# A change to a kernel

A Trainium2 kernel in raw Bass. Each change is traced through the code before it is run; then its result is given, and at the end why.

## The inputs

From the reference program:

~~~python
D_MODEL = 1024
BATCH = 1
SEQ = 512
DEPTH = 1
SSD_EXPAND = 2
D_INNER = SSD_EXPAND * D_MODEL
SSD_HEAD_DIM = 64
SSD_HEADS = D_INNER // SSD_HEAD_DIM
SSD_GROUPS = 8
SSD_STATE = 128
SSD_CONV = 5
SSD_CHUNK = 128
CONV_DIM = D_INNER + 2 * SSD_GROUPS * SSD_STATE
ATTN_HEAD_DIM = 64
ATTN_Q_HEADS = D_MODEL // ATTN_HEAD_DIM
ATTN_KV_HEADS = 4
ATTN_WIDTH = ATTN_Q_HEADS * ATTN_HEAD_DIM
KV_WIDTH = ATTN_KV_HEADS * ATTN_HEAD_DIM
WINDOW = 128
BLOCK = 128
N_BUCKETS = 32
MAX_DISTANCE = 128
D_FF = 4 * D_MODEL
EPS = 1e-6
IN_SPLITS = (D_INNER, CONV_DIM, 2 * SSD_HEADS, ATTN_WIDTH, KV_WIDTH, KV_WIDTH, 2 * D_MODEL)
N_IN = sum(IN_SPLITS)
N_MEM = 256
MIX_WIDTH = D_MODEL
M_HEADS = 4
M_WIDTH = MIX_WIDTH // 2
M_DV = M_WIDTH // M_HEADS
M_DK = M_DV // 2
CONV_K = 4
CHUNK = 64
F_BIAS_LO = 3.0
F_BIAS_HI = 6.0
A_HEADS = 4
A_DV = 128
A_WIDTH = A_HEADS * A_DV
Q_LORA = 256
KV_LORA = 128
NOPE_DIM = 128
ROPE_DIM = 64
A_QK = NOPE_DIM + ROPE_DIM
ROPE_THETA = 10000.0
X_HEADS = 4
def setup_inputs(seed=0):
    out = dict(first_inputs(seed))
    for name, value in second_inputs(seed + 1).items():
        if name != "x":
            out[name + "_2"] = value
    return out
def setup_inputs(seed=0):
    import zlib
    import numpy as np
    out = dict(_drawn_inputs(seed))
    spreads = {}
    factors = {'d_skip': 2.787,
     'attn_sink': 8.0,
     'norm_mix_g_2': 4.614,
     'conv_b_2': 7.895,
     'b_igate_2': 64.0,
     'm_out_g_2': 8.0,
     'cq_norm_g_2': 8.0,
     'ckv_norm_g_2': 6.325,
     'qk_norm_q_2': 8.0,
     'qk_norm_k_2': 8.0,
     'a_out_g_2': 7.409,
     'norm_x_g_2': 8.0,
     'norm_mem_g_2': 8.0,
     'xq_norm_g_2': 8.0,
     'xk_norm_g_2': 8.0,
     'norm_ffn_g_2': 4.51}
    for name, (base, spread) in spreads.items():
        noise = np.random.default_rng([zlib.crc32(name.encode()), seed]).standard_normal(out[name].shape)
        drawn = base * np.exp(spread * noise) if base else spread * noise
        out[name] = __import__('jax').numpy.asarray(drawn.astype(out[name].dtype))
    for name, factor in factors.items():
        out[name] = (out[name] * factor).astype(out[name].dtype)
    return out
~~~

## The kernel

This version passes the check below. Parts that the changes do not touch are left out, as marked.

~~~python
from contextlib import ExitStack
import numpy as np
import concourse.bass as bass
from concourse import mybir
F32 = mybir.dt.float32
F32R = mybir.dt.float32r
I32 = mybir.dt.int32
ALU = mybir.AluOpType
ACT = mybir.ActivationFunctionType
AX = mybir.AxisListType
P = 128
S = 512
# ... lines 13 to 30 left out
M_HEADS, M_DV, M_DK = 4, 128, 64
# ... lines 32 to 34 left out
A_QK = NOPE + ROPE
# ... lines 36 to 38 left out
def build_program(nc, io, out):
    ctx = ExitStack()
    with ctx:
        def sb(name, shape, dt=F32):
# ... lines 43 to 70 left out
        lstat = sb("latent_stats", [P, 64])
        small = sb("small", [P, 128])
# ... lines 73 to 156 left out
        def cols_act(act, first, last, bank):
# ... lines 158 to 161 left out
            act.drain().then_inc(cols_ready, 1)
# ... lines 163 to 271 left out
        def stage_end(eng, name):
            n = stage_at.get(name, 0) + 1
            stage_at[name] = n
            eng.drain().then_inc(stage_done, 1)
# ... lines 276 to 329 left out
        def pe_panel_tokens(pe, L, i, j0, X, only=None, width=None):
# ... lines 331 to 361 left out
        def preload(act, func):
            if preloads["n"]:
                act.wait_ge(warmed, preloads["n"])
            preloads["n"] += 1
            act.activation(warm[:], one[:], func).then_inc(warmed, 1)
# ... lines 367 to 382 left out
        def act_to_features(act, dst, d0, nb, gain, tiles, ring=banks[4:8], first=0):
            for b in range(first, nb):
# ... lines 385 to 387 left out
                scale = gain(b) if gain else 1.0
                act.activation(dst[0][:, d0 + b, 0:tiles * P], ring[b % len(ring)][:, 0:tiles * P], ACT.Copy,
                               scale=scale).then_inc(tp_hi, 1)
        def dve_to_features(dve, dst, d0, nb, gain, tiles, ring=banks[4:8], first=0):
            for b in range(first, nb):
# ... lines 393 to 396 left out
                hi = dst[0][:, d0 + b, 0:tiles * P].bitcast(F32)
                lo = dst[1][:, d0 + b, 0:tiles * P]
                if gain:
                    ins = dve.scalar_tensor_tensor(lo, src, gain(b), hi, ALU.mult, ALU.subtract)
                else:
                    ins = dve.tensor_tensor(lo, src, hi, ALU.subtract)
# ... lines 403 to 406 left out
        ss, var, rstd = small[:, 0:16], small[:, 16:32], small[:, 32:48]
        def act_row_stats(act, pieces, n, landed=None):
            c = rs_n["act"]
            rs_n["act"] += 1
            for i, (src, scratch) in enumerate(pieces):
                if landed:
                    act.wait_ge(landed[i], 16)
                act.activation(scratch, src, ACT.Square, accum_out=ss[:, i:i + 1])
            act.drain().then_inc(rs_sum, 1)
            act.wait_ge(rs_var, c + 1)
            act.activation(rstd[:, 0:n], var[:, 0:n], ACT.Sqrt).then_inc(rs_sqrt, 1)
        def dve_row_stats(dve, n, width, per=1):
# ... lines 419 to 421 left out
            src = ss[:, 0:n]
            if per > 1:
                dve_link(dve.tensor_reduce(var[:, 0:n], ss[:, 0:n * per].rearrange("p (n k) -> p n k", k=per), AX.X, ALU.add))
# ... lines 425 to 427 left out
            dve_link(dve.reciprocal(rstd[:, 0:n], rstd[:, 0:n]))
# ... lines 429 to 431 left out
        eps_col = small[:, 64:65]
        nx_sq, nx_acc, nx_sum, nx_root, nx_hi, nx_lo, nx_add = (sem(f"nx_{k}") for k in ("sq", "acc", "sum", "root", "hi", "lo", "add"))
# ... lines 434 to 439 left out
        nx_n = {k: 0 for k in ("sq", "acc", "sum", "root", "rooted", "hd")}
        def square_act(act, src):
            k = nx_n["sq"]
            nx_n["sq"] += 1
# ... lines 444 to 471 left out
        def root_act(act):
            nx_n["root"] += 1
            act.wait_ge(nx_sum, nx_n["root"])
            act.activation(nstat, banks[4][:, 0:T], ACT.Sqrt, scale=1.0 / D, bias=eps_col).then_inc(nx_root, 1)
        def root_dve(dve):
            nx_n["rooted"] += 1
            dve.wait_ge(nx_root, nx_n["rooted"])
            dve.reciprocal(nstat, nstat).then_inc(nx_inverse, 1)
            row_dve(dve)
        def square_root_dve(dve):
            dve.wait_ge(nx_sum, nx_n["acc"] // DB)
            dve_link(dve.tensor_scalar(nstat, banks[4][:, 0:T], 1.0 / D, EPS, ALU.mult, ALU.add))
            dve.reciprocal(nstat, nstat).then_inc(nx_inverse, 1)
# ... lines 485 to 489 left out
        def unscaled_act(act, gain, ready, dst=h_x, slow=False):
            for b in range(DB):
                act.wait_ge(*ready(b))
                act.activation(dst[0][:, b, :], xT[:, b, :], ACT.Copy, scale=colv(gain, b)).then_inc(nx_hi, 1)
# ... lines 494 to 500 left out
            else:
                nx_n["root"] += 1
# ... lines 503 to 551 left out
        def start_act(act):
            preload(act, ACT.Sqrt)
            act_row_stats(act, [(XIN[:, t, :], XSQUARE[:, t, :]) for t in range(T)], T, x_landed)
        def start_scale_act(act):
            act.wait_ge(x_rstd, 1)
            for t in range(2, T):
                act.activation(XIN[:, t, :], XIN[:, t, :], ACT.Copy, scale=rstd[:, t:t + 1]).then_inc(x_scaled, 1)
        def start_dve(dve):
            dve_row_stats(dve, T, D)
            dve.drain().then_inc(x_rstd, 1)
            for t in range(2):
                dve.tensor_scalar(XIN[:, t, :], XIN[:, t, :], rstd[:, t:t + 1], None, ALU.mult).then_inc(x_scaled, 1)
# ... lines 564 to 616 left out
        def dt_stage_act(act):
            act.wait_ge(acc_ready, L_dt.b0 + 1)
            act.activation(dtT[0:64, :], acc(L_dt, 0, 0, 64), ACT.Copy).then_inc(acc_free, 1)
            act.activation(tmps[7][:, 0:64], colv("a_log", 0, 64), ACT.Exp).then_inc(dt_act, 1)
            act.wait_ge(dt_dve, 1)
            act.activation(tmps[2], tmps[1], ACT.Exp).then_inc(dt_act, 1)
# ... lines 623 to 625 left out
            act.activation(OUTD, banks[5][:, 0:256], ACT.Exp).then_inc(dt_act, 1)
            act.activation(STW, banks[5][:, 256:512], ACT.Exp).then_inc(dt_act, 1)
            total = banks[6][:, 0:256].rearrange("p (c d h) -> p c d h", c=T, d=2)
            act.activation(CHD[:, 1:3, 0, :], total[:, 1:3, 0, :], ACT.Exp)
            for n in (1, 2):
                act.activation(CHD[:, n, 1, :], total[:, chunk_of(1, n), 1, :], ACT.Exp)
            act.drain().then_inc(dt_act, 1)
        def softplus_tail(dve, e, u, lnu, d1, m, out_lp):
# ... lines 634 to 636 left out
            dve_link(dve.reciprocal(d1, d1))
# ... lines 638 to 640 left out
        def dt_stage_dve(dve):
# ... lines 642 to 644 left out
            bias = colv("dt_bias", 0, 64).unsqueeze(1).broadcast_to([P, T, 64])
            dve_link(dve.tensor_tensor(v.rearrange(c_h, c=T), banks[4][:, 0:256].rearrange(c_h, c=T), bias, ALU.add))
# ... lines 647 to 703 left out
        def conv_center_act(act, g, b):
# ... lines 705 to 707 left out
            act.activation(PB[g % 2][:, b, :], acc(L, j), ACT.Identity, scale=colv(f"conv_w{CONV // 2}", cb),
                           bias=colv("conv_b", cb)).then_inc(conv_raw, 1)
        def conv_column(g, b):
            return (16 + g, 24 + g, 2 * g, 2 * g + 1)[b]
        def conv_dve(dve, g, b):
# ... lines 713 to 717 left out
            for k in others:
                s = k - mid
                lo, hi = max(0, -s), S - max(0, s)
                ins = dve.scalar_tensor_tensor(dst[:, lo:hi], src[:, lo + s:hi + s], colv(f"conv_w{k}", conv_column(g, b)), dst[:, lo:hi],
# ... lines 722 to 823 left out
        def chunk_act(act, g, c):
# ... lines 825 to 828 left out
            act.activation(EX, banks[4][:], ACT.Exp).then_inc(df_exp, 1)
# ... lines 830 to 885 left out
        gn_sum, gn_mean, gn_sqrt, gn_root = (sem(f"gn_{k}") for k in ("sum", "mean", "sqrt", "root"))
        def gnorm_act(act, g):
            act.wait_ge(y_done, 4 * g + 4)
            y, scratch = XTOK[g % 2], ZTOK[g % 2]
            for t in range(T):
                act.activation(scratch[:, t, :], y[:, t, :], ACT.Square, accum_out=ss[:, t:t + 1])
            act.drain().then_inc(gn_sum, 1)
            act.wait_ge(gn_mean, g + 1)
            act.activation(rstd[:, 0:T], var[:, 0:T], ACT.Sqrt).then_inc(gn_sqrt, 1)
            preload(act, ACT.Exp if g + 1 < GROUPS else ACT.Sigmoid)
            act.wait_ge(gn_root, g + 1)
            for t in range(T):
                ins = act.activation(y[:, t, :], y[:, t, :], ACT.Copy, scale=rstd[:, t:t + 1])
            ins.then_inc(rs_x, 1)
        def gnorm_dve(dve, g):
            dve.wait_ge(gn_sum, g + 1)
            dve.tensor_scalar(var[:, 0:T], ss[:, 0:T], 1.0 / 256, EPS, ALU.mult, ALU.add).then_inc(gn_mean, 1)
            dve.wait_ge(gn_sqrt, g + 1)
            dve.reciprocal(rstd[:, 0:T], rstd[:, 0:T]).then_inc(gn_root, 1)
# ... lines 905 to 911 left out
        def gate_act(act, L, b, dst, c0):
            act.wait_ge(acc_ready, L.b0 + b + 1)
            act.activation(dst, acc(L, b), ACT.Sigmoid, bias=colv("b_gate", c0 + b)).then_inc(acc_free, 1)
# ... lines 915 to 954 left out
        def ssd_stage_act(act):
# ... lines 956 to 961 left out
            for g in range(GROUPS):
# ... lines 963 to 967 left out
                preload(act, ACT.Sqrt if g else ACT.Exp)
                if g:
                    gnorm_act(act, g - 1)
                for c in range(T):
# ... lines 972 to 986 left out
                    if c + 1 < T:
                        preload(act, ACT.Exp)
            gate_act(act, L_gate_ssd, 5, SSD_GATE[5], 0)
            preload(act, ACT.Sqrt)
# ... lines 991 to 1028 left out
        def ssd_out_act(act):
# ... lines 1030 to 1032 left out
            for b in range(DB):
                act.wait_ge(mt_ready, b + 1)
                act.activation(MEMT[:, b, :], banks[4 + b % 4][:, 0:N_MEM], ACT.Copy, scale=colv("norm_mem", b)).then_inc(mt_read, 1)
            act.wait_ge(mt_read, DB)
            act.dma_start(mem_dram.ap(), xa[:, 0:2048]).then_inc(mem_saved, 16)
        def ssd_out_dve(dve):
            dve.wait_ge(load_done, 16 * 3)
            dve_row_stats(dve, 2, D)
            for t in range(2):
                ins = dve.tensor_scalar(MEMS[:, t, :], MEM[:, t, :], rstd[:, t:t + 1], None, ALU.mult)
# ... lines 1043 to 1049 left out
        at_s, at_m, at_p, at_t, at_c, at_o, at_out = (sem(f"at_{k}") for k in ("s", "m", "p", "t", "c", "o", "out"))
# ... lines 1051 to 1055 left out
        def at_step(hooks, u):
            for do in (hooks or {}).get(u, ()):
                do()
        def attn_pe(pe, units, mem, hooks=None):
# ... lines 1060 to 1071 left out
            def turn(u):
# ... lines 1073 to 1093 left out
            for u in range(len(units) + 4):
                at_step(hooks, u)
                if u < len(units):
                    scores(u)
                if 3 <= u < len(units) + 3:
                    turn(u - 3)
                if u >= 4:
                    weigh(u - 4)
        def attn_act(act, units, mem, hooks=None):
            n0 = at_base["act"]
            at_base["act"] += len(units)
            def probs(u):
# ... lines 1106 to 1110 left out
                act.activation(L, L, ACT.Exp, scale=-1.0, bias=stat[:, s:s + 1], accum_out=stat[:, s + 1:s + 2]).then_inc(at_p, 1)
# ... lines 1112 to 1118 left out
            for u in range(len(units) + 3):
                at_step(hooks, u)
# ... lines 1121 to 1124 left out
        def attn_dve(dve, units, mem, hooks=None):
            n0 = at_base["dve"]
            at_base["dve"] += len(units)
            def logits(u):
# ... lines 1129 to 1139 left out
                dve.tensor_tensor_reduce(L, score_bank[n % 2][:, 0:w["n"]], w["bias"], -w["scale"], w["low"], ALU.add, ALU.min,
                                         stat[:, s:s + 1]).then_inc(at_m, 1)
            def result(u):
# ... lines 1143 to 1146 left out
                dve_link(dve.reciprocal(stat[:, s + 3:s + 4], stat[:, s + 1:s + 2]))
# ... lines 1148 to 1154 left out
            for u in range(len(units) + 4):
                at_step(hooks, u)
# ... lines 1157 to 1167 left out
        def bias_act(act):
            act.wait_ge(br_ready, 1)
            act.activation(bias_row[0:16, :], banks[7][0:16, :], ACT.Copy, scale=8.0).then_inc(br_done, 1)
# ... lines 1171 to 1188 left out
        def window_units():
            units = []
            for g in range(KV_HEADS):
                for r in range(REP):
                    h = g * REP + r
                    for n in range(T):
                        k0, k1 = max(0, n - 1) * P, min(T, n + 2) * P
                        j0 = k0 - (n - 1) * P
                        units.append(dict(
                            q=[(QS[g % 2][:, r, n * P:(n + 1) * P], KS[g % 2][:, part, k0:k1]) for part in range(2)],
                            n=k1 - k0, bias=BIAS[:, r, j0:j0 + k1 - k0], scale=HD ** -0.5, low=colv("neg_sink", h), sink=colv("neg_sink", h),
# ... lines 1200 to 1212 left out
        def window_pe(pe):
# ... lines 1214 to 1216 left out
            hooks = {}
            def parts(u, L, b=0):
                for n in range(DB // PART):
                    hooks[u + n] = [lambda n=n: pe_panel(pe, L, 0, 0, h_x, only=b, ks=range(n * PART, (n + 1) * PART))]
            for g in range(1, KV_HEADS):
# ... lines 1222 to 1226 left out
                hooks[u + AT_V].append(lambda g=g: window_v_pe(pe, g))
            for u, b in GATE_TAIL:
                parts(u, L_gate_attn[b])
            attn_pe(pe, window_units(), WMEM, hooks)
# ... lines 1231 to 1269 left out
        def window_act(act):
# ... lines 1271 to 1277 left out
            hooks = {}
            def hook(u, f, *args):
                hooks.setdefault(u, []).append(lambda: f(act, *args))
# ... lines 1281 to 1291 left out
            attn_act(act, window_units(), WMEM, hooks)
# ... lines 1293 to 1295 left out
        def window_dve(dve):
# ... lines 1297 to 1300 left out
            hooks = {}
            for g in range(1, KV_HEADS):
                u = UNITS * (g - 1) + 1
                for b in range(2):
                    hooks[u + AT_Q + (b + 1) * DB // PART] = [lambda g=g, b=b: window_q_dve(dve, g, b)]
                hooks[u + AT_KV + DB // PART] = [lambda g=g: window_k_dve(dve, g)]
            attn_dve(dve, window_units(), WMEM, hooks)
# ... lines 1308 to 1331 left out
        def mix_act(act):
# ... lines 1333 to 1341 left out
            preload(act, ACT.Sqrt)
# ... lines 1343 to 1385 left out
        def mlp_act(act, k):
            for half in range(2):
# ... lines 1388 to 1404 left out
                if half == 1 and k == 0:
                    preload(act, ACT.Sqrt)
# ... lines 1407 to 1460 left out
        HEAD_INVERSE = [stat[:, 8 + 4 * i:12 + 4 * i] for i in range(2)]
# ... lines 1462 to 1479 left out
        SQUARES = [a_free_hi[:, 3, :], a_free_hi[:, 12, :]]
# ... lines 1481 to 1488 left out
        ml = {k: sem("ms_" + k) for k in ("gates", "rows", "conv", "uc", "qk", "act", "dve", "pe", "arg", "exp", "w", "num", "out", "sq", "inverse", "bc", "head", "ss", "root")}
        lt = {k: sem("lt_" + k) for k in ("ang", "sin", "table", "ss", "root", "inverse", "low", "kr", "red", "qn", "k", "kn", "turn", "kept")}
        la = {k: sem("la_" + k) for k in ("sq", "sum", "root", "inverse", "row", "out")}
        SUM_BANK, ROW_RING = banks[4], banks[5:8]
        def rope_tables_dve(dve):
# ... lines 1494 to 1514 left out
            dve.drain().then_inc(lt["ang"], 1)
        def rope_tables_act(act):
            act.wait_ge(lt["ang"], 1)
            k, c = A(2176, 128), A(2304, 128)
            for dst, src, sign in ((SINM, k, -1.0), (SINP, k, 1.0), (COS, c, 1.0)):
                act.activation(dst.rearrange("p t f -> p (t f)"), src, ACT.Sin, scale=sign).then_inc(lt["sin"], 1)
# ... lines 1521 to 1583 left out
        def gate_rows_dve(dve):
# ... lines 1585 to 1592 left out
            dve.drain().then_inc(ml["dve"], 1)
        def gates_act(act):
            r2, e, u, lnu = GATE_PARTS[0:4]
            act.wait_ge(ml["dve"], 1)
            act.activation(e, r2, ACT.Exp).then_inc(ml["act"], 1)
            act.wait_ge(ml["dve"], 2)
            act.activation(lnu, u, ACT.Ln).then_inc(ml["act"], 1)
        def tokens_act(act, L, i, dst, func=ACT.Copy, width=None, only=None):
            width = width or L.w
            for j in range(T // 2):
# ... lines 1603 to 1605 left out
                for t in range(2):
# ... lines 1607 to 1611 left out
                    ins = act.activation(out_, src, func, scale=nstat[:, row:row + 1])
# ... lines 1613 to 1617 left out
        def low_rank_squares_act(act):
            act.wait_ge(acc_free, L_low.b0 + 2)
            unused = flat(a_free_hi, 4, 4)
            for c, n, src in ((0, 256, CQT), (4, 128, CKT[:, :, 0:128]), (8, 64, CKT[:, :, 128:192])):
                for t in range(T):
                    w = 128 * (c + t)
                    act.activation(unused[:, w:w + n] if c else a_free_lo[:, 4 + t, 0:n], src[:, t, :], ACT.Square, accum_out=lstat[:, c + t:c + t + 1])
            act.drain().then_inc(lt["ss"], 1)
            act.wait_ge(lt["ss"], 1)
            for c, n in ((0, 256), (4, 128), (8, 64)):
                ins = act.activation(lstat[:, c:c + T], lstat[:, c:c + T], ACT.Sqrt, scale=1.0 / n, bias=eps_col)
            ins.then_inc(lt["root"], 1)
        def low_rank_scale_act(act):
            act.wait_ge(lt["inverse"], 1)
            for t in range(T):
                act.activation(CQT[:, t, :], CQT[:, t, :], ACT.Copy, scale=lstat[:, t:t + 1])
            for t in range(T):
                ins = act.activation(CKT[:, t, 0:128], CKT[:, t, 0:128], ACT.Copy, scale=lstat[:, 4 + t:5 + t])
            ins.then_inc(lt["low"], 1)
        def low_rank_dve(dve):
            dve.wait_ge(lt["root"], 1)
            dve.reciprocal(lstat[:, 0:12], lstat[:, 0:12]).then_inc(lt["inverse"], 1)
            dve.wait_ge(lt["inverse"], 1)
            dve_link(dve.tensor_tensor(KX, CKT[:, :, 128:192], lstat[:, 8:12].unsqueeze(2).broadcast_to([P, T, ROPE]), ALU.mult))
# ... lines 1642 to 1651 left out
        def q_root_act(act, t):
            act.wait_ge(lt["red"], 2 * t + 2)
            c = 12 + 8 * t
            act.activation(lstat[:, c:c + 4], lstat[:, c:c + 4], ACT.Sqrt, scale=1.0 / NOPE, bias=eps_col)
            act.activation(lstat[:, c + 4:c + 8], lstat[:, c + 4:c + 8], ACT.Sqrt, scale=1.0 / ROPE, bias=eps_col).then_inc(lt["root"], 1)
        def q_sums_dve(dve, i):
# ... lines 1658 to 1660 left out
            sq = SQUARES[i % 2][:, 0:384].rearrange("p (h f) -> p h f", h=2)
            dve.tensor_reduce(lstat[:, c:c + 2], sq[:, :, 0:NOPE], AX.X, ALU.add)
            dve.tensor_reduce(lstat[:, c + 4:c + 6], sq[:, :, NOPE:A_QK], AX.X, ALU.add).then_inc(lt["red"], 1)
        def q_norm_dve(dve, t):
            c = 12 + 8 * t
            q = QT[t].rearrange("p (h f) -> p h f", h=A_HEADS)
            dve.wait_ge(lt["root"], t + 2)
            dve_link(dve.reciprocal(lstat[:, c:c + 8], lstat[:, c:c + 8]))
            dve.tensor_tensor(q[:, :, 0:NOPE], q[:, :, 0:NOPE], lstat[:, c:c + 4].unsqueeze(2).broadcast_to([P, A_HEADS, NOPE]), ALU.mult)
            dve_link(dve.tensor_tensor(TURNED[0], q[:, :, NOPE:A_QK], lstat[:, c + 4:c + 8].unsqueeze(2).broadcast_to([P, A_HEADS, ROPE]), ALU.mult))
# ... lines 1671 to 1682 left out
        def k_sums_dve(dve, i):
# ... lines 1684 to 1686 left out
            dve.tensor_reduce(lstat[:, c:c + 2], K_SQUARES[i % 4], AX.X, ALU.add).then_inc(lt["red"], 1)
        def k_root_act(act):
            act.wait_ge(lt["red"], 4 * T)
            act.activation(lstat[:, 44:60], lstat[:, 44:60], ACT.Sqrt, scale=1.0 / NOPE, bias=eps_col).then_inc(lt["root"], 1)
        def k_norm_dve(dve):
            dve.wait_ge(lt["root"], T + 2)
            dve_link(dve.reciprocal(lstat[:, 44:60], lstat[:, 44:60]))
            for t in range(T):
                k = KT[t].rearrange("p (h f) -> p h f", h=A_HEADS)
                r = lstat[:, 44 + 4 * t:48 + 4 * t].unsqueeze(2).broadcast_to([P, A_HEADS, NOPE])
# ... lines 1697 to 1699 left out
        def turn_pe(pe, f):
# ... lines 1701 to 1715 left out
            mm.then_inc(lt["turn"], 1)
        def turned_act(act, f):
            act.wait_ge(lt["turn"], f + 1)
# ... lines 1719 to 1722 left out
            else:
                dst, gain, t = (QN, "qn", f) if f < 4 else (KN, "kn", f - 6)
                act.activation(dst[:, :, t * P:(t + 1) * P], bank[:].rearrange("p (h f) -> p h f", h=A_HEADS), ACT.Copy,
                               scale=colv(gain)).then_inc(lt["kept"], 1)
# ... lines 1727 to 1812 left out
        def mlstm_num_pe(pe, h):
            for bj in range(T):
                u = 4 * h + bj
                pe.wait_ge(ml["w"], u + 1)
                if h:
                    pe.wait_ge(ml["sq"], u - 3)
                for bs in range(bj + 1):
                    c = EOFF[bs] + (bj - bs) * P
                    mm = pe.matmul(NUM[bj][:, 0:129], EWS[h % 2][:, c:c + P], VM[:, bs, h + 1, :], start=(bs == 0), stop=(bs == bj))
                mm.then_inc(ml["num"], 1)
        def mlstm_bc_pe(pe, h):
            if h:
                pe.wait_ge(ml["exp"], 4 * h)
            else:
                pe.wait_ge(lt["kept"], 4)
            pe.matmul(banks[7][:], ident[0:4, h:h + 1].broadcast_to([4, P]), ROW[1], start=True, stop=True).then_inc(ml["bc"], 1)
        def mlstm_arg_dve(dve, h):
            dve.wait_ge(ml["bc"], h + 1)
            blocks = "p (t f) -> p t f"
            dve.tensor_tensor(MDIAG[h % 2].rearrange(blocks, t=T), banks[7][:].rearrange(blocks, t=T),
                              MMASK.unsqueeze(1).broadcast_to([P, T, P]), ALU.add).then_inc(ml["arg"], 1)
        def mlstm_exp_act(act, h):
            act.wait_ge(ml["arg"], h + 1)
            if h >= 2:
                act.wait_ge(ml["num"], 4 * (h - 1))
            for bs in range(T):
                c, n, g = EOFF[bs], S - bs * P, GCOL[:, bs, h:h + 1]
                ins = act.activation(EWS[h % 2][:, c:c + P], MDIAG[h % 2][:, bs * P:(bs + 1) * P], ACT.Exp, bias=g)
                if n > P:
                    ins = act.activation(EWS[h % 2][:, c + P:c + n], banks[7][:, (bs + 1) * P:S], ACT.Exp, bias=g)
                ins.then_inc(ml["exp"], 1)
        def mlstm_act(act):
            conv_act2(act, 0)
            cq_act(act, 0)
            conv_act2(act, 1)
            cq_act(act, 1)
            split_high_act(act, L_low)
            conv_act2(act, 2)
            gates_in_act(act)
            split_high_act(act, L_v, 0)
            ckv_act(act, 0)
            conv_act2(act, 3)
            gates_act(act)
            ckv_act(act, 1)
            low_rank_squares_act(act)
            for h in range(M_HEADS):
                act.wait_ge(acc_ready, L_low.b0 + T // 2 + h + 1)
                p0 = 64 * (h % 2)
                act.activation(QM[p0:p0 + 64, h // 2, :], acc(L_low, T // 2 + h, 0, 64), ACT.Copy)
                act.activation(KM[p0:p0 + 64, h // 2, :], acc(L_low, T // 2 + h, 64, P), ACT.Copy).then_inc(acc_free, 1)
            split_high_act(act, L_v, 1)
            low_rank_scale_act(act)
            for i in range(2):
                for j in range(2):
                    if i and j:
                        act_to_features(act, a_x, 8, 2, lambda b: colv("cq", b), T, banks[4:6])
                        act_to_features(act, a_x, 10, 1, lambda b: colv("ckv"), T, banks[6:7])
                        act.wait_ge(lt["kr"], 2)
                        act.activation(KR, banks[7][:], ACT.Copy)
                    tokens_act(act, L_v, i, lambda t: VM[:, t, 2 * i + 1:2 * i + 3, 0:128], only=j)
                if i == 0:
                    act.wait_ge(ml["dve"], 4)
                    act.activation(ROW[2], ROW[3], ACT.Exp, scale=-1.0).then_inc(ml["act"], 1)
            split_high_act(act, L_gate_m[0])
            for i in range(2 * T):
                q_block_act(act, i)
                if i == 0:
                    act.wait_ge(ml["pe"], 1)
                    act.activation(GCOL, banks[6][:, 0:16].rearrange("p (t h) -> p t h", t=T), ACT.Copy)
                    act.activation(NCOL, banks[6][:, 16:32].rearrange("p (t h) -> p t h", t=T), ACT.Copy).then_inc(ml["act"], 1)
                if i >= 3 and i % 2:
                    q_root_act(act, (i - 3) // 2)
            q_root_act(act, T - 1)
            tokens_act(act, L_gate_m[0], 0, lambda t: OM[:, t, 0:256], ACT.Sigmoid)
            split_high_act(act, L_gate_m[1])
            for i in range(2 * T):
                k_block_act(act, i)
            for f in range(6):
                turned_act(act, f)
            k_root_act(act)
            tokens_act(act, L_gate_m[1], 0, lambda t: OM[:, t, 256:512], ACT.Sigmoid, only=0)
            preload(act, ACT.Exp)
            mlstm_exp_act(act, 0)
            tokens_act(act, L_gate_m[1], 0, lambda t: OM[:, t, 256:512], ACT.Sigmoid, only=1)
            preload(act, ACT.Exp)
            for f in range(6, 10):
                turned_act(act, f)
# ... lines 1900 to 1915 stand in the diff
            conv_dve2(dve)
            gates_dve(dve)
            gate_rows_dve(dve)
            low_rank_dve(dve)
            dve_to_features(dve, a_x, 8, 2, lambda b: colv("cq", b), T, banks[4:6])
            dve_to_features(dve, a_x, 10, 1, lambda b: colv("ckv"), T, banks[6:7])
            for i in range(2 * T):
                q_sums_dve(dve, i)
                if i >= 3 and i % 2:
                    q_norm_dve(dve, (i - 3) // 2)
            q_norm_dve(dve, T - 1)
            for i in range(2 * T):
                k_sums_dve(dve, i)
            k_norm_dve(dve)
            dve_link(dve.tensor_scalar(MMASK, m_gt[:].bitcast(F32), NEG, None, ALU.mult))
            mlstm_arg_dve(dve, 0)
            for h in range(M_HEADS):
                for bs in range(T):
                    u = 4 * h + bs
                    n = S - bs * P
                    E = EWS[h % 2][:, EOFF[bs]:EOFF[bs] + n]
                    dve.wait_ge(ml["exp"], u + 1)
                    dve.wait_ge(ml["qk"], u + 1)
                    dve.scalar_tensor_tensor(E, QK_RING[u % 3][:, 0:n], M_DK ** -0.5, E, ALU.mult, ALU.mult).then_inc(ml["w"], 1)
                if h:
                    mlstm_out_dve(dve, h - 1)
                if h + 1 < M_HEADS:
                    mlstm_arg_dve(dve, h + 1)
            mlstm_out_dve(dve, M_HEADS - 1)
        def mlstm_out_dve(dve, h):
            total, size, inverse = stat[:, 0:4], stat[:, 4:8], HEAD_INVERSE[h % 2]
            dve.wait_ge(ml["num"], 4 * h + T)
            for bj in range(T):
                ins = dve.tensor_copy(total[:, bj:bj + 1], NUM[bj][:, 128:129])
            dve_link(ins)
            dve_link(dve.scalar_tensor_tensor(size, total, -1.0, total, ALU.mult, ALU.max))
            dve_link(dve.tensor_tensor(size, size, NCOL[:, :, h], ALU.max))
            if h >= 2:
                dve.wait_ge(ml["sq"], 4 * (h - 1))
            dve_link(dve.reciprocal(inverse, size))
# ... lines 1956 to 1961 stand in the diff
            sl = slice(h * P, (h + 1) * P)
            for bj in range(T):
                ins = act.activation(OM[:, bj, sl], OM[:, bj, sl], ACT.Copy, scale=rstd[:, 4 * h + bj:4 * h + bj + 1])
            ins.then_inc(ml["head"], 1)
        def latent_units():
            units = []
            for h in range(A_HEADS):
                rows = slice(64 * (h % 2), 64 * (h % 2) + 64)
                for n in range(T):
                    nk = (n + 1) * P
                    sl = slice(n * P, (n + 1) * P)
                    units.append(dict(q=[(QN[:, h, sl], KN[:, h, 0:nk]), (QR[rows, h // 2, sl], KR[rows, 0:nk])], n=nk,
                                      bias=cmask[:, (3 - n) * P:S], scale=A_QK ** -0.5, low=3e38, sink=None, loaded=None,
# ... lines 1975 to 1981 stand in the diff
            attn_pe(pe, latent_units(), AMEM, hooks)
            pe.wait_ge(tp_free, first + 4)
            for b in range(4):
                pe_panel(pe, L_out2, b // 2, b // 2, a_x, only=b % 2, ks=range(0, 4))
            pe.wait_ge(rs_x, rsx_n["pe"] + 1)
            rsx_n["pe"] += 1
            pe_to_features(pe, OA, T, 4)
        def latent_act(act):
# ... lines 1990 to 1996 stand in the diff
            attn_act(act, latent_units(), AMEM, hooks)
            act_row_stats_heads(act)
            act_to_features(act, a_x, 4, 4, lambda b: colv("a_out", b), T)
# ... lines 2000 to 2007 stand in the diff
            heads_norm_dve(dve, OA, 1.0 / A_DV)
            dve_to_features(dve, a_x, 4, 4, lambda b: colv("a_out", b), T)
        def act_row_stats_heads(act):
            c = rs_n["act"]
            rs_n["act"] += 1
            act.drain().then_inc(rs_sum, 1)
            act.wait_ge(rs_var, c + 1)
            act.activation(rstd[:, 0:16], var[:, 0:16], ACT.Sqrt).then_inc(rs_sqrt, 1)
        def heads_norm_dve(dve, o_, inv_width):
            rs_n["dve"] += 1
            c = rs_n["dve"]
            dve.drain()
            dve.tensor_scalar(var[:, 0:16], ss[:, 0:16], inv_width, EPS, ALU.mult, ALU.add).then_inc(rs_var, 1)
            dve.wait_ge(rs_sqrt, c)
            dve_link(dve.reciprocal(rstd[:, 0:16], rstd[:, 0:16]))
            for h in range(4):
                for t in range(T):
                    hs = o_[:, t, h * P:(h + 1) * P]
                    ins = dve.tensor_scalar(hs, hs, rstd[:, 4 * h + t:4 * h + t + 1], None, ALU.mult)
            ins.then_inc(rs_x, 1)
        def memory_pool(pool):
            memory = MEMB.rearrange("p (b s) -> p b s", b=DB)
            pool.wait_ge(mem_loaded, 16)
            pool.wait_ge(acc_ready, L_gate_m[1].b0 + 2)
            parts = [slice(2 * i, 2 * i + 2) for i in range(4)]
            for k in parts:
                pool.tensor_tensor(h_hi[:, k, 0:N_MEM], memory[:, k], one[:].unsqueeze(2).broadcast_to([P, 2, N_MEM]), ALU.mult).then_inc(mem_hi, 1)
            for i, k in enumerate(parts):
                pool.wait_ge(mem_hi, i + 1)
                ins = pool.tensor_tensor(h_lo[:, k, 0:N_MEM], memory[:, k], h_hi[:, k, 0:N_MEM].bitcast(F32), ALU.subtract)
            ins.then_inc(mem_lo, 1)
        def sums_pe(pe, col, squares, p0=0, tiles=T):
            for t in range(tiles):
                for i, sq in enumerate(squares):
                    mm = pe.matmul(SUM_BANK[:, col + t:col + t + 1], sq[p0:P, t * P:(t + 1) * P], one[p0:P, :],
                                   start=(i == 0), stop=(i == len(squares) - 1))
            mm.then_inc(la["sum"], 1)
        def rows_pe(pe, n, tiles=T):
            pe.wait_ge(la["inverse"], 1)
            if n >= 3:
                pe.wait_ge(la["out"], n - 2)
            col = CROSS_ITEMS[n][0]
            for t in range(tiles):
                mm = pe.matmul(ROW_RING[n % 3][:, t * P:(t + 1) * P], lstat[:, col + t:col + t + 1].broadcast_to([P, P]), ident[:],
                               start=True, stop=True)
            mm.then_inc(la["row"], 1)
        def scale_dve(dve, n, outs, p0=0, tiles=T):
            dve.wait_ge(la["row"], n + 1)
            for rows, gain in outs:
                ins = dve.scalar_tensor_tensor(rows, rows, gain, ROW_RING[n % 3][p0:P, 0:tiles * P], ALU.mult, ALU.mult)
            ins.then_inc(la["out"], 1)
        XO = A(0, 2048).rearrange("p (t f) -> p t f", t=T)
        XVT = A(2048, 1024).rearrange("p (h s) -> p h s", h=4)
        XK = A(4096, 1024).rearrange("p (h s) -> p h s", h=4)
        XV = A(5120, 1024).rearrange("p (t f) -> p t f", t=2)
        XQ = A(6144, 2048).rearrange("p (h s) -> p h s", h=4)
        SQX = A(8192, 2048).rearrange("p (i s) -> p i s", i=4)
        XMEM = unit_memory(8192, N_MEM)
        xa_v, xa_vt, xa_q = sem("xa_v"), sem("xa_vt"), sem("xa_q")
        X_TILES = N_MEM // P
        CROSS_ITEMS = [(X_TILES * h, X_TILES) for h in range(X_HEADS)] + [(X_TILES * X_HEADS + T * h, T) for h in range(X_HEADS)]
        cross_cols = (X_TILES + T) * X_HEADS
        def cross_units():
            return [dict(q=[(XQ[:, h, n * P:(n + 1) * P], XK[:, h, :])], n=N_MEM, bias=cmask[:, 0:N_MEM], scale=X_HD ** -0.5, low=3e38,
                         sink=None, loaded=None, v=[XV[:, kb, h * P:(h + 1) * P] for kb in range(X_TILES)], out=XO[:, n, h * P:(h + 1) * P])
                    for h in range(X_HEADS) for n in range(T)]
        def cross_pe(pe):
            for b in range(4):
                pe_panel(pe, L_out2, b // 2, b // 2, a_x, only=b % 2, ks=range(4, DB), ready=counted(tp_free, tp_n["pe"] - 4 - 4))
            for i in range(2, L_out2.n):
                pe_panel(pe, L_out2, i, i, a_x)
            pe.wait_ge(mem_lo, 1)
            for i in range(L_kvx.n):
                pe_panel(pe, L_kvx, i, i, h_x, ntok=N_MEM)
                if i == 0:
                    root_sum_pe(pe)
                if i == 1:
                    root_row_pe(pe)
            pe_panel_rows(pe, L_qx, 0, a_upper_x, normed("norm_x"))
            pe_panel(pe, L_qx, 1, 1, a_upper_x)
            for h in range(X_HEADS):
                pe.wait_ge(la["sq"], h + 1)
# ... lines 2090 to 2097 left out
            for h in range(X_HEADS):
                pe.wait_ge(la["sq"], X_HEADS + h + 1)
# ... lines 2100 to 2111 left out
        def cross_act(act):
            preload(act, ACT.Sqrt)
# ... lines 2114 to 2116 left out
            act.wait_ge(nx_inverse, nx_n["root"])
            for h in range(X_HEADS):
                act.activation(SQX[:, h, 0:N_MEM], XK[:, h, :], ACT.Square).then_inc(la["sq"], 1)
            for h in range(X_HEADS):
                act.wait_ge(acc_free, L_qx.b0 + h + 1)
                act.wait_ge(la["sum"], h + 1)
                act.activation(SQX[:, h, :], XQ[:, h, :], ACT.Square).then_inc(la["sq"], 1)
# ... lines 2124 to 2128 left out
            act.activation(lstat[:, 0:cross_cols], SUM_BANK[:, 0:cross_cols], ACT.Sqrt, scale=1.0 / X_HD, bias=eps_col).then_inc(la["root"], 1)
            preload(act, ACT.Exp)
            attn_act(act, cross_units(), XMEM)
            act_to_features(act, a_x, 0, 4, None, T)
        def cross_dve(dve):
# ... lines 2134 to 2138 left out
            dve.wait_ge(la["root"], 1)
            dve.reciprocal(lstat[:, 0:cross_cols], lstat[:, 0:cross_cols]).then_inc(la["inverse"], 1)
# ... lines 2141 to 2143 left out
            dve.drain().then_inc(xa_q, 1)
# ... lines 2145 to 2186 left out
        def _(pool):
            for t, value in ((ident[:], 0.0), (m_le[:], 1.0), (m_ge[:], 1.0), (GT, 1.0), (LT, 1.0), (one[:], 1.0), (cmask[:], 0.0)):
                pool.memset(t, value).then_inc(const_made, 1)
            pool.memset(eps_col, EPS).then_inc(const_made, 1)
# ... lines 2191 to 2356 left out
~~~

## The check

Each version is built for the chip and then run in the instruction-level simulator with its race detector on. The run must end, and the outputs must be finite and agree with the reference within bounds. A version can fail by a data race, a semaphore race, a deadlock, NaN or inf, wrong values, a read of memory that it has not written, or a refusal by the build. The simulator fills memory that was never written with NaN and refuses most reads of bytes that still belong to an earlier tile.

## Change 1, to the kernel above

~~~diff
--- before.py
+++ after.py
@@ -1900,16 +1900,11 @@
             for h in range(M_HEADS):
                 if h + 1 < M_HEADS:
                     mlstm_exp_act(act, h + 1)
-                else:
-                    preload(act, ACT.Sqrt)
                 for bj in range(T):
                     u = 4 * h + bj
                     act.wait_ge(ml["out"], u + 1)
                     act.activation(a_free_hi[:, h, bj * P:(bj + 1) * P], NUM[bj][:, 0:128], ACT.Square, scale=HEAD_INVERSE[h % 2][:, bj:bj + 1],
                                    accum_out=ss[:, u:u + 1]).then_inc(ml["sq"], 1)
-            act.drain().then_inc(ml["ss"], 1)
-            act.wait_ge(ml["ss"], 1)
-            act.activation(rstd[:, 0:16], ss[:, 0:16], ACT.Sqrt, scale=1.0 / M_DV, bias=eps_col).then_inc(ml["root"], 1)
         def mlstm_dve(dve):
             ones_v = VM[:, :, :, 128:129]
             dve.memset(ones_v, 1.0)
@@ -1956,6 +1951,14 @@
             for bj in range(T):
                 gated = OM[:, bj, h * P:(h + 1) * P]
                 dve.scalar_tensor_tensor(gated, NUM[bj][:, 0:128], inverse[:, bj:bj + 1], gated, ALU.mult, ALU.mult).then_inc(ml["out"], 1)
+        def heads_root_act(act):
+            act.drain().then_inc(ml["ss"], 1)
+            act.wait_ge(ml["ss"], 1)
+            act.activation(rstd[:, 0:16], ss[:, 0:16], ACT.Sqrt, scale=1.0 / M_DV, bias=eps_col).then_inc(ml["root"], 1)
+            preload(act, ACT.Exp)
+        def heads_root_dve(dve):
+            dve.wait_ge(ml["root"], 1)
+            dve.reciprocal(rstd[:, 0:16], rstd[:, 0:16]).then_inc(ml["inverse"], 1)
         def heads_scale_act(act, h):
             if h == 0:
                 act.wait_ge(ml["inverse"], 1)
@@ -1975,7 +1978,7 @@
                                       v=[VL[:, h, kb, :] for kb in range(n + 1)], out=OA[:, n, h * P:(h + 1) * P],
                                       square=(a_free_hi[:, 15, 0:P], ss[:, 4 * h + n:4 * h + n + 1])))
             return units
-        HEAD_AT = {"scale": 2, "turn": 4, "hi": 5, "lo": 6}
+        HEAD_AT = {"scale": 5, "turn": 7, "hi": 8, "lo": 9}
         def latent_pe(pe):
             first = tp_n["pe"]
             hooks = {HEAD_AT["turn"] + h: [lambda h=h: pe_to_features(pe, OM, T, h + 1, OM_RING, counted(ml["head"], 0), first=h)] for h in range(4)}
@@ -1990,7 +1993,7 @@
             act.dma_start(MEMB, mem_dram.ap()).then_inc(mem_loaded, 16)
             preload(act, ACT.Exp)
             gain = gain_of("m_out")
-            hooks = {}
+            hooks = {HEAD_AT["scale"] - 1: [lambda: heads_root_act(act)]}
             for h in range(4):
                 hooks.setdefault(HEAD_AT["scale"] + h, []).append(lambda h=h: heads_scale_act(act, h))
                 hooks.setdefault(HEAD_AT["hi"] + h, []).append(lambda h=h: act_to_features(act, a_x, 0, h + 1, gain, T, OM_RING, first=h))
@@ -2000,8 +2003,7 @@
         def latent_dve(dve):
             gain = gain_of("m_out")
             hooks = {}
-            dve.wait_ge(ml["root"], 1)
-            dve.reciprocal(rstd[:, 0:16], rstd[:, 0:16]).then_inc(ml["inverse"], 1)
+            hooks[HEAD_AT["scale"]] = [lambda: heads_root_dve(dve)]
             for h in range(4):
                 hooks.setdefault(HEAD_AT["lo"] + h, []).append(lambda h=h: dve_to_features(dve, a_x, 0, h + 1, gain, T, OM_RING, first=h))
             attn_dve(dve, latent_units(), AMEM, hooks)
~~~

### Trace

1. Hunks in order.
 - `mlstm_act` loses `preload(act, ACT.Sqrt)`, the drain on `ml["ss"]`, and the Sqrt from `ss[:, 0:16]` into `rstd[:, 0:16]` that increments `ml["root"]`.
 - New `heads_root_act` holds those three instructions plus an Exp preload. New `heads_root_dve` holds the `ml["root"]` wait and the reciprocal.
 - `HEAD_AT` goes from 2/4/5/6 to 5/7/8/9.
 - `latent_act` hooks the root at step 4.
 - `latent_dve` loses its opening wait and reciprocal, and hooks them at step 5.

2. Operands: the Sqrt reads SBUF `ss`, with `bias=eps_col` and a float scale, and writes SBUF `rstd`. These are the same operands as before and legal on the Scalar engine. The removed preload only warms a table. The Trainium skill (ScalarE: Activation LUTs) says a load is placed before each activation that needs one, so Sqrt without a preload remains correct.

3. Does the Sqrt still see all 16 mLSTM sums? ACT writes `ss[:, u:u + 1]` for u=0, 7 and 15 in `mlstm_act`. Later, on the same engine, `act.drain().then_inc(ml["ss"], 1)` and `act.wait_ge(ml["ss"], 1)` precede the read. The producer side is ordered.

4. Can the hooks wait on each other for ever? ACT step 4 needs only its own drain and earlier warmups. DVE step 5 waits for `ml["root"]` at 1, raised by ACT step 4. ACT step 5 runs `heads_scale_act` for h=0 and waits for `ml["inverse"]` at 1, raised by DVE step 5. DVE step 4 handles old units whose inputs come from ACT steps up to 3. PE head transposes start at step 7, after ACT's scales from 5. No cycle appears in the printed lines.

5. Who else writes `ss` while the root is delayed? `latent_units` gives each unit `square=(a_free_hi[:, 15, 0:P], ss[:, 4 * h + n:4 * h + n + 1])`. Unit 0 (h=0, n=0) targets `ss[:, 0:1]`, unit 1 `ss[:, 1:2]`, and unit 15 `ss[:, 15:16]`. These are exactly the columns the moved Sqrt reads. The scratch, block 15 of `a_free_hi`, is apart from the mLSTM blocks 0 to 3.

6. Which engine writes those columns? The body of `result` is partly left out. However, `heads_norm_dve` reads `ss[:, 0:16]` after only `dve.drain()`, with no wait on `rs_sum`, while `act_row_stats_heads` only drains. A drain of DVE covers DVE's own writes, so in a passing kernel the sums come from DVE. That places the square in `result(u)`.

7. At which step does DVE reach `result(0)`? `attn_dve` runs `range(len(units) + 4)`, or 20 trips for 16 units, matching a lag of 4. PE's `if u >= 4: weigh(u - 4)` produces its input at step 4. So `result(0)` is at DVE step 4, `result(1)` at step 5 and `result(15)` at step 19. The hook with the `ml["root"]` wait is at step 5, after `result(0)` was issued.

8. Does a dependency chain put `result(0)` after ACT's step 4 hook anyway? Its data comes from `weigh(0)`. `attn_act` runs `range(len(units) + 3)`, which fits a last lag of 3: unit 0's turned probabilities are kept at ACT step 3, before the step 4 hook. In front of `weigh(0)`, PE issues `scores(4)` and `turn(1)`. `score_bank[n % 2]` ties `scores(4)` to DVE's reading of unit 2, and `turn(1)` needs `probs(1)`. None of these needs ACT step 4 or later. The PE head hooks begin at 7. The copy bodies are left out, so this lag is inferred from the loop bounds.

9. Before the change, `latent_dve` opened with `dve.wait_ge(ml["root"], 1)`, so every `result` write followed ACT's read of `ss`. That wait was also the write-after-read guard, and it now stands one step late for column 0. From unit 1 on, the step 5 hook precedes `result(1)`, so columns 1 to 15 are covered.

10. Does `rstd` have a similar conflict? ACT writes it at step 4, DVE inverts it after `ml["root"]`, and ACT scales after `ml["inverse"]`. `heads_norm_dve` and its Sqrt come after the attention loops. That chain closes. The `stat` columns in `mlstm_out_dve` are untouched.

11. Weighing: the one open place is `ss[:, 0:1]`, read by the delayed Sqrt on ACT and written by DVE in `result(0)` with no ordering between them. If DVE lands first, head 0 tile 0 also gets a wrong scale, but the unordered pair is met on any schedule by a race detector. Forecast: a data race on `ss` between the Scalar and Vector engines.

Verdict before the run: it fails with a data race (chance of passing: 13 in 100).

### Result

The version failed with a data race.

~~~text
RaceCondition: Single-core race (core 0)
WRITE(small) without proper synchronization with prior op READ(small) which is Activation instruction #877, but this WRITE is only synchronized with Activation instructions through #875.
Prior Instruction I-4540 : ACT Activation wait:S[ms_ss]>=1 out=[dt.float32@small_set+32:[[128, 128], [1, 16]]] in=[dt.float32@small_set:[[128, 128], [1, 16]], dt.float32@small_set+64:[[128, 128], [1, 1]], 0.0078125, 0] func=ActivationFunctionType.Sqrt  update:S[ms_root]++1
Current Instruction I-7698 : DVE TENSOR_TENSOR_REDUCE wait:S[at_out]>=65 out=[dt.float32@a_free_hi_set+7680:[[8192, 128], [1, 128]], dt.float32@small_set:[[128, 128], [1, 1]]] in=[dt.float32@arena_set:[[10240, 128], [1, 128]], dt.float32@arena_set:[[10240, 128], [1, 128]], 0, 1] isa_opcode=174 verify=True op_name=TENSOR_TENSOR_REDUCE rd1_en=True subdim=0 shape=CustomDveShape.TTSS imm2=0.0 row=2 perf_max=0 stateful=False 
~~~

## Trying a fix

Step 9 found this fault. I-4540 is the delayed Sqrt reading `small` columns 0 to 15 on ACT; I-7698 is `result(0)` on DVE writing column 0, synchronized only through #875. DVE's `ml["root"]` wait must precede that write; the hook one step earlier keeps the delay.

~~~diff
--- before.py
+++ after.py
@@ -2004,5 +2004,5 @@
             gain = gain_of("m_out")
             hooks = {}
-            hooks[HEAD_AT["scale"]] = [lambda: heads_root_dve(dve)]
+            hooks[HEAD_AT["scale"] - 1] = [lambda: heads_root_dve(dve)]
             for h in range(4):
                 hooks.setdefault(HEAD_AT["lo"] + h, []).append(lambda h=h: dve_to_features(dve, a_x, 0, h + 1, gain, T, OM_RING, first=h))
~~~

`attn_dve` calls `at_step` first in each trip, so at step 4 the `ml["root"]` wait and the reciprocal precede `result(0)`, and all 16 columns are guarded. ACT's step 4 hook likely needs only DVE steps up to 3, so no cycle should form. What remains is a hidden hazard in the opening attention steps that the old initial wait also covered; DVE's run up to `result(0)` without a report makes that less likely. Chance of passing: 88 in 100.

The patched version passed the check.

The run confirms that the wait one step earlier orders `result(0)` after the read, and that the simulator's run still ends; the patched version was not run on a chip. The patch cures the fault and keeps the delayed root. It gives up one step of slack: DVE's step 4 work, `logits(4)` likely included, now waits for ACT's root. The forecast's "likely needs only DVE steps up to 3" guessed at left-out bodies.

## Why change 1 failed

The Trainium skill (Trainium Architecture — The Big Picture) has the rule: engines run independently, and unsynchronised access to the same memory is a real hazard. Before the change the opening wait of `latent_dve` put every latent sum after ACT's read. If DVE landed first on a chip, head 0, tile 0 would be scaled from the wrong sum. The table switch before `Sqrt`, about 2.7 µs, leaves room for it (not run).

The trace in hindsight. Steps 5 to 9 decided it, and they hold: the shared column, the DVE writer, the write at step 4 against the wait at step 5, and the guard that the old opening wait had been. Step 1 is loose: `heads_root_act` has the drain, the wait and the `Sqrt`, but not the `preload(act, ACT.Sqrt)` that it also lists, which is dropped, as step 2 says.

Steps 6 to 8 rested on left-out bodies. The message confirms the DVE writer and the column. The step numbers stay inferred from loop bounds, though the patched version, which moves the wait by just that one step and passes, bears them out. Step 4 checked for a cycle in printed lines only. The patched version waits on DVE one step earlier still and ends, which settles that doubt for the simulator. Step 10's `rstd` chain keeps its order there, and no second fault showed.

To carry over. When a wait at the head of a stage is moved into a later pipeline step, list every read and write the engine issues before the new place and check each against the other engine's accesses that the wait had covered, here the write of unit 0's accumulator column against the `Sqrt`'s read.
